# A change to a kernel

A Trainium2 kernel in raw Bass. Each change is traced through the code before it is run; then its result is given, and at the end why.

## The inputs

From the reference program:

~~~python
D_MODEL = 1024
BATCH = 1
SEQ = 1024
DEPTH = 1
PLE_DIM = 256
EXPAND = 2
D_MIX = EXPAND * D_MODEL
D_HGRN = D_MIX // 2
D_FOX = D_MIX - D_HGRN
HGRN_HEAD_DIM = 128
HGRN_HEADS = D_HGRN // HGRN_HEAD_DIM
FOX_HEAD_DIM = 64
FOX_HEADS = D_FOX // FOX_HEAD_DIM
HGRN_CHUNK = 32
FOX_BLOCK = 128
NORM_EPS = 1e-6
D_IN = 4 * D_HGRN + 4 * D_FOX + FOX_HEADS
SPLIT_POINTS = tuple(D_HGRN * j for j in range(1, 5)) + tuple(4 * D_HGRN + D_FOX * j for j in range(1, 5))
DEPTH_2 = 2
GRID_W = 64
CTX_LEN = 256
N_MIXERS = 2
HEAD_DIM = 64
N_HEADS = D_MODEL // HEAD_DIM
A_KV_HEADS = 4
A_GROUPS = N_HEADS // A_KV_HEADS
A_WINDOW = 128
A_BLOCK = 128
A_INNER = N_HEADS * HEAD_DIM
A_KV_DIM = A_KV_HEADS * HEAD_DIM
A_IN_DIM = 2 * A_INNER + 2 * A_KV_DIM
B_KH_MAX = 8
B_KW = 16
B_QW = 16
B_REG_W = 2 * B_KW
B_INNER = N_HEADS * HEAD_DIM
B_IN_DIM = 4 * B_INNER
ROPE_BASE = 10000.0
LN_EPS = 1e-5
NEG_INF = -1e30
DEEPNORM_ALPHA = (2.0 * DEPTH_2) ** 0.25
N_LAYERS_B = DEPTH_2 // 2
def setup_inputs(seed=0):
    out = dict(first_inputs(seed))
    for name, value in second_inputs(seed + 1).items():
        if name != "x":
            out[name + "_2"] = value
    return out
def setup_inputs(seed=0):
    import zlib
    import numpy as np
    out = dict(_drawn_inputs(seed))
    spreads = {}
    factors = {'b_ada_2': 8.0, 'a_sink_2': 45.56, 'b_rel_bias_2': 4.457, 'ctx_2': 2.828}
    for name, (base, spread) in spreads.items():
        noise = np.random.default_rng([zlib.crc32(name.encode()), seed]).standard_normal(out[name].shape)
        drawn = base * np.exp(spread * noise) if base else spread * noise
        out[name] = __import__('jax').numpy.asarray(drawn.astype(out[name].dtype))
    for name, factor in factors.items():
        out[name] = (out[name] * factor).astype(out[name].dtype)
    return out
~~~

## The kernel

This version passes the check below. Parts that the changes do not touch are left out, as marked.

~~~python
from contextlib import ExitStack
import numpy as np
import concourse.bass as bass
from concourse import mybir
F32 = mybir.dt.float32
F32R = mybir.dt.float32r
I32 = mybir.dt.int32
ALU = mybir.AluOpType
ACT = mybir.ActivationFunctionType
AX = mybir.AxisListType.X
ds = bass.ds
P = 128
T = 1024
D = 1024
C = 256
TC = T + C
KT = D // P
CH = 512
# ... lines 19 to 24 left out
GRID_W = 64
BIG = -1e30
EPS = 1e-6
LN_EPS = 1e-5
# ... lines 29 to 35 stand in the diff
U_OUT = U_FOX + 4 * PAIRS
U_PLE = U_OUT + 2 * KT
U_GATE = U_PLE + 2
U_A = U_GATE + KT
U_A_OUT = U_A + 20
U_B = U_A_OUT + KT
U_B_OUT = U_B + 4 * PAIRS
UNITS = U_B_OUT + KT
assert UNITS % 2 == 0
def build_program(nc, a):
    ctx = ExitStack()
    def sb(name, shape, dt=F32, at=None):
        return (at or ctx).enter_context(nc.sbuf_tensor(name, shape, dt))
    def sem(name):
        return ctx.enter_context(nc.semaphore(name))
    with ctx:
        ps = ctx.enter_context(nc.psum_tensor("ps", [P, 8 * CH], F32))
        def bank(b, n=1):
            return ps[:, b * CH:(b + n) * CH]
        h_dram = nc.dram_tensor("residual", [KT, P, TC], F32).ap()
        y_dram = nc.dram_tensor("y_parts", [2, 17, P, TC], F32).ap()
        consts = sb("consts", [P, K_END])
        vecs = sb("vecs", [P, V_END])
        ident = consts[:, K_ID:K_ID + P]
# ... lines 60 to 64 left out
        ones_mean = sb("ones_mean", [P, P])
        small = sb("small", [P, 8])
# ... lines 67 to 79 left out
        std = sb("std", [P, TC // P])
        stat_var = sem("stat_var")
# ... lines 82 to 91 left out
        def token_means(pe, src, cols, b, k, n=KT):
# ... lines 93 to 96 left out
        def broadcast_means(pe, src, cols, b, start, stop):
            for c in range(0, cols, CH):
                w = min(CH, cols - c)
                mm = pe.matmul(ps[:, b * CH + c:b * CH + c + w], ones_mean[:], src[:, c:c + w], start=start, stop=stop)
            return mm
        def token_variances(dve, cols, b, junk):
            for j in range(cols // P):
                t = slice(b * CH + j * P, b * CH + (j + 1) * P)
                ins = dve.tensor_tensor_reduce(junk[:, j * P:(j + 1) * P], ps[:, t], ident, 1.0, small[:, 0:1],
                                               ALU.mult, ALU.add, std[:, j:j + 1])
            ins.then_inc(stat_var, 1)
        def standard_deviations(act, cols, b, eps):
            n = cols // P
            src = std[:, 0:n] if b is None else ps[:, b * CH:b * CH + n]
            nc.scalar.activation(std[:, 0:n], src, ACT.Sqrt, bias=eps).then_inc(stat_sd, 1)
        def load_sqrt_table(act):
            nc.scalar.activation(small[:, 7:8], small[:, 1:2], ACT.Sqrt)
        def inverse_diagonals(dve, cols, diag, norm):
            n = cols // P
            dve.wait_ge(stat_sd, norm)
            dve.reciprocal(std[:, 0:n], std[:, 0:n])
            dve.drain()
            dve.scalar_tensor_tensor(diag[:, 0:cols].rearrange("p (j t) -> p j t", t=P),
                                     ident.unsqueeze(1).broadcast_to([P, n, P]), float(D),
                                     std[:, 0:n].unsqueeze(2).broadcast_to([P, n, P]), ALU.mult, ALU.mult
                                     ).then_inc(stat_diag, 1)
        def spread_rows(pe, cols, diag, b, norm, busy=0):
# ... lines 124 to 129 left out
        def project(pe, n, slot, hi, lo, chunks, done, tiles=range(KT), first=0, start=True, stop=True, last=True,
                    ready=None, tiles_outer=False, late=None):
            pe.wait_ge(w_ready, n + 1)
            steps = [(c, i) for c in range(len(chunks)) for i in range(len(tiles))]
            if tiles_outer:
                steps.sort(key=lambda s: s[1])
            for c, i in steps:
                cols, out, waits = chunks[c]
                if i == 0:
                    for s, v in waits:
                        pe.wait_ge(s, v)
                if ready and (c == 0):
                    pe.wait_ge(*ready(i))
                if late and c == 1 and i == len(tiles) - 1:
                    pe.wait_ge(*late)
                for p, (w, u) in enumerate(((whi, hi), (whi, lo), (wlo, hi))):
                    mm = pe.matmul(out, w(slot, tiles[i]), u[:, first + i, cols],
                                   start=start and i == 0 and p == 0,
                                   stop=stop and i == len(tiles) - 1 and p == 2)
                if i == len(tiles) - 1:
                    mm.then_inc(w_used if last and c == len(chunks) - 1 else done, 1)
        def stream_loads(sp):
            for s in range(2):
                sp.dma_start(raw[:, s, :], a["w_stream"][s]).then_inc(raw_loaded[s], 16)
# ... lines 154 to 425 left out
        def hgrn_act(act, after):
# ... lines 427 to 432 left out
            for step in [s for turn in H_TURNS for s in turn]:
                what, h = step[0], step[1] if len(step) > 1 else None
                if what == "E":
                    ch = step[1]
                    n, c = ch["head"], ch["c"]
                    src, cols = bank(ch["bank"]), slice(c * CH, (c + 1) * CH)
# ... lines 439 to 443 left out
                    elif ch["kind"] == "Q":
# ... lines 445 to 447 left out
                        ins = nc.scalar.activation(q_t[:, cols], src, ACT.Copy, scale=float(P) ** -0.5)
# ... lines 449 to 520 left out
        def hgrn_dve(dve, after):
# ... lines 522 to 535 left out
            def add_state(h, lv):
                add = ps[:, 6 * CH + lv * P:6 * CH + (lv + 1) * P]
# ... lines 538 to 845 left out
            def free(self, b):
                return [(self.shifted, PAIRS * self.NA)] + self.all_copied(PAIRS) + [(self.left, PAIRS * self.NB)]
# ... lines 848 to 863 left out
        class Flow:
# ... lines 865 to 1116 left out
            def free(self, b):
                return [[(self.shifted, self.count["S"]), (self.freed, self.count["G"]), (self.left, self.count["seg"]),
                         self.user[b] if b >= self.p_bank else None][b // 2]]
# ... lines 1120 to 1258 left out
            def dve(self, dve, steps, start, masks, evacuate, load):
                for step in steps:
                    if step[0] == "S":
# ... lines 1262 to 1268 left out
                        for i in range(len(rows[0])):
# ... lines 1270 to 1272 left out
                            for hd in range(2):
# ... lines 1274 to 1277 left out
                                ins = dve.tensor_tensor_reduce(
# ... lines 1279 to 1381 left out
        def fox_evacuate_act(act, ch):
            src, cols = fox.projected(ch), slice(ch["c0"], ch["c0"] + ch["n"])
# ... lines 1384 to 1402 left out
        def fox_evacuate_dve(dve, ch):
            src, cols = fox.projected(ch), slice(ch["c0"], ch["c0"] + ch["n"])
# ... lines 1405 to 1516 left out
        def out1_pe(pe):
            with pe.Fori(0, 2) as i:
                for r in range(2):
                    pe.wait_ge(y4_loaded[r], 16 * 16)
                    for m in range(4):
                        free = [(o_added, i * (m + 1))] + fox.free(2 * m) + fox.free(2 * m + 1)
# ... lines 1523 to 1561 left out
        def out1_dve(dve):
            dve.wait_ge(cond_set, 1)
            for what, n in OUT1_ORDER:
                if what == "pair":
                    dve.wait_ge(ada_loaded[n % 4], 16 * (n // 4 + 1))
                    for j in range(2):
                        w = ada_pair(n)[:, j, :]
                        for i, out in ((0, x_in[:, 1, :]), (1, w if n < 16 else x_in[:, 1, :])):
                            if i == 0 or n >= 16:
                                dve.drain()
                            ins = dve.tensor_tensor_reduce(out, w, cond[:, i, :], 1.0, small[:, 0:1], ALU.mult, ALU.add,
                                                           ada[:, 2 * n + j, i:i + 1])
                    ins.then_inc(ada_done, 1)
# ... lines 1575 to 1577 left out
                elif what == "low":
                    dve.wait_ge(p_hi_set, 1)
                    dve.tensor_tensor(p_lo, p_raw, p_hi.bitcast(F32), ALU.subtract).then_inc(p_lo_set, 1)
                else:
# ... lines 1582 to 1585 left out
                    dve.tensor_tensor(h_sb[:, n, :], bank(2 * m, 2), x_in[:, 0, :], ALU.add).then_inc(o_added, 1)
            dve.drain()
            modulation(dve, 1)
        def ple_pe(pe):
            pe.wait_ge(p_lo_set, 1)
            for half in range(2):
                for m in range(4):
                    j = 4 * half + m
                    free = [(ple_done, j - 1)] if j >= 2 else [(o_added, 5 + j)]
                    project(pe, U_PLE + half, half, p_hi, p_lo, two_chunks(2 * (m % 2), free), ple_chunk,
                            tiles=(2 * m, 2 * m + 1), last=m == 3)
        def gate_pe(pe):
            pe.wait_ge(ple_done, KT)
            with pe.Fori(0, KT // 2) as i:
                for m in range(2):
                    free = [(g_sig, i * 2 + (m - 1))] if m else [(g_sig, i * 2)]
                    project(pe, i * 2 + (U_GATE + m), m, r_hi, r_lo, two_chunks(2 * m, free), g_chunk,
                            ready=lambda k: (h_lo_set, k + 1))
        def ple_act(act):
            act.wait_ge(w_used, U_OUT + 12)
            for k in range(KT):
                act.wait_ge(o_added, k + 1)
                nc.scalar.copy(r_hi[:, k, :], h_sb[:, k, :]).then_inc(h_hi_set, 1)
            for m in range(KT):
                act.wait_ge(ple_chunk, 2 * (m + 1) - (m + 1) // 4)
                act.wait_ge(w_used, U_PLE + (m + 1) // 4)
                nc.scalar.copy(ple[:, m, :], bank(2 * (m % 2), 2)).then_inc(ple_done, 1)
            act.wait_ge(ada_done, PAIRS_ADA)
            act.dma_start(ctx_in[:], a["ctx_t"]).then_inc(ctx_loaded, 16)
            with act.Fori(0, KT // 2) as i:
                for m in range(2):
# ... lines 1617 to 1621 left out
                    nc.scalar.activation(sq4[:], h_sb[:, ds(i * 2 + m, 1), :].rearrange("p a t -> p (a t)"),
                                         ACT.Square).then_inc(n4_sq, 1)
        def ple_dve(dve):
            for k in range(KT):
# ... lines 1626 to 1628 left out
                dve.tensor_tensor(r_lo[:, k, :], h_sb[:, k, :], r_hi[:, k, :].bitcast(F32),
                                  ALU.subtract).then_inc(h_lo_set, 1)
            dve.wait_ge(ple_done, KT)
            dve.memset(acc4[:], 0.0)
            with dve.Fori(0, KT // 2) as i:
                for m in range(2):
# ... lines 1635 to 1638 left out
                    dve.tensor_tensor(row(h_sb), row(h_sb), sig[:, 0, :], ALU.add).then_inc(g_added, 1)
                    dve.wait_ge(n4_sq, i * 2 + (m + 1))
                    dve.tensor_tensor(acc4[:], acc4[:], sq4[:], ALU.add).then_inc(n4_acc, 1)
# ... lines 1642 to 1653 left out
        def store_h3(act):
            for k in range(KT):
                act.wait_ge(n4_h, k + 1)
                act.dma_start(h_dram[k, :, 0:T], h_sb[:, k, :]).then_inc(h_stored, 16)
            act.wait_ge(ctx_loaded, 16)
            act.dma_start(h_dram[:, :, T:TC].rearrange("k p t -> p k t"), ctx_in[:]).then_inc(h_stored, 16)
# ... lines 1660 to 1668 left out
        def scale_h3(dve):
            for k in range(KT):
                dve.scalar_tensor_tensor(h_sb[:, k, :], h_sb[:, k, :], vecs[:, V_FINAL + k:V_FINAL + k + 1],
                                         bank(6, 2), ALU.mult, ALU.mult).then_inc(n4_h, 1)
        class Layer:
            def __init__(self, l, name, n_out, cols, first=None, by_parts=False):
                self.by_parts = by_parts
                self.l, self.name, self.n_out, self.cols, self.base = l, name, n_out, cols, l * KT
                self.chunks = [(0, CH), (CH, CH), (T, C)][:3 if cols == TC else 2]
                area = ctx.enter_context(ExitStack())
                self.yh = sb(f"{name}_out_yh", [P, KT, cols], F32R, area)
                self.yl = sb(f"{name}_out_yl", [P, KT, cols], F32R, area)
                self.acc = sb(f"{name}_acc", [P, cols], at=area)
                self.res = sb(f"{name}_res", [P, 2, cols], at=area)
                sb(f"{name}_gate", [P, 2, 3], at=area)
                self.tmp = sb(f"{name}_tmp", [P, 1, cols], at=area)
                self.cond = sb(f"{name}_cond", [P, D], at=area)
# ... lines 1686 to 1708 stand in the diff
                         {0: list(waits), T: list(ctx_waits)}.get(t, [])) for t, n in self.chunks]
            def flat(self, b):
                return ps[:, b * CH:b * CH + self.cols]
            def load_parts(self, sp, mixer):
                sp.wait_ge(w_used, self.n_out)
                def load(k, cols, done):
                    for part, dst in ((0, self.yh), (1, self.yl)):
                        sp.dma_start(dst[:, k, cols].bitcast(F32), y_dram[part, k, :, cols]).then_inc(done, 16)
                sp.wait_ge(mixer.spilled, 32 * (mixer.turns0 + KT - 1))
                for k in range(KT - 1):
                    load(k, slice(0, self.cols), self.y_first)
                if self.by_parts:
                    sp.wait_ge(mixer.spilled_early, 32 * (mixer.early0 + len(mixer.early)))
                    for cols in mixer.early:
                        load(KT - 1, cols, self.y_early)
                sp.wait_ge(mixer.spilled, 32 * (mixer.turns0 + KT))
                load(KT - 1, mixer.late if self.by_parts else slice(0, self.cols), self.y_last)
            def pe(self, pe, mixer):
                last = (self.y_last, 32 * (self.l + 1))
# ... lines 1728 to 1753 stand in the diff
                def residual(i):
                    for m in range(2):
                        act.wait_ge(self.added, i * 2 + self.base)
                        act.dma_start(self.res[:, m, :], h_dram[i * 2 + m, :, 0:self.cols]).then_inc(self.res_loaded, 16)
# ... lines 1758 to 1763 left out
                    act.dma_start(self.rows[:], rows_dram).then_inc(rows_loaded, 16)
                if self.l == 0:
                    act.dma_start(self.cond[:], a["cond"][0:1, :].broadcast_to([P, D])).then_inc(cond_loaded, 16)
# ... lines 1767 to 1793 stand in the diff
                    if step == 0:
                        dve.wait_ge(cond_set, 2)
                    dve.wait_ge(ada_loaded[step // 2], 16 * (PAIRS_ADA // 4 + 1))
                    for j in range(2):
                        w = self.ada_w[:, 2 * (step % 2) + j, :]
                        dve.drain()
                        ins = dve.tensor_tensor_reduce(self.ada_x[:], w, self.cond[:], 1.0, small[:, 0:1], ALU.mult,
                                                       ALU.add, ada[:, 40 + 2 * step + j, 0:1])
                    ins.then_inc(ada_done, 1)
                    if step == 3:
# ... lines 1804 to 1811 stand in the diff
                    dve.wait_ge(self.res_loaded, 32 * i + (16 * self.base + 32))
                    if l == 1:
                        dve.wait_ge(rows_loaded, 16)
                        dve.scalar_tensor_tensor(self.res[:, m, :], self.res[:, m, :], vecs[:, V_LNG + k:V_LNG + k + 1],
                                                 self.rows[:], ALU.mult, ALU.mult)
                    parts = [slice(t, t + n) for t, n in self.chunks] if k == KT - 1 else [slice(0, self.cols)]
                    for part, cols in enumerate(parts):
                        last = part == len(parts) - 1
# ... lines 1820 to 1822 left out
                        chunks = (len(self.chunks) - 1) * k + min(part + 1, len(self.chunks) - 1) if len(parts) > 1 \
                            else (len(self.chunks) - 1) * (k + 1)
                        dve.wait_ge(self.chunk, chunks + 2 * self.base)
                        if last:
                            dve.wait_ge(w_used, self.n_out + k + 1)
                        for c, src in spans:
                            if c.start < T:
                                ins = dve.tensor_scalar(self.tmp[:, 0, c], src, gate[:, 0:1], gate[:, 2:3],
                                                        ALU.mult, ALU.add)
                            else:
                                ins = dve.tensor_scalar(self.tmp[:, 0, c], src, gate[:, 1:2], None, ALU.mult)
                        if last:
                            ins.then_inc(self.gated, 1)
                        dve.drain()
                        ins = dve.scalar_tensor_tensor(self.h[:, k, cols], self.res[:, m, cols], ALPHA,
# ... lines 1838 to 1856 stand in the diff
                    dve.scalar_tensor_tensor(self.h[:, k, 0:T], self.h[:, k, 0:T],
                                             vecs[:, V_LNG + 8 * self.l + k:V_LNG + 8 * self.l + k + 1],
                                             ps[:, 0:T], ALU.mult, ALU.mult).then_inc(self.normed, 1)
        class Modulated:
            def __init__(self, l, name, u, source, rows, first=None):
                self.l, self.u, self.source, self.rows = l, u, source, rows
                self.area = ctx.enter_context(ExitStack())
                self.hi = sb(f"{name}_u_hi", [P, KT, TC], F32R, self.area)
                self.lo = sb(f"{name}_u_lo", [P, KT, TC], F32R, self.area)
                self.base = l * 2 * KT
# ... lines 1867 to 1872 left out
            def ready(self, k):
# ... lines 1874 to 1878 left out
            def act(self, act, i):
                for k in range(KT):
                    s = i * KT + k
                    act.wait_ge(self.made, self.base + s + 1)
                    n = (T, C)[i]
                    nc.scalar.activation(self.hi[:, k, self.part(i)], self.u[:, s % 2, 0:n], ACT.Identity,
                                         bias=mod_shift[:, self.l, k, i:i + 1]).then_inc(self.hi_set, 1)
            def dve(self, dve, i):
                n = (T, C)[i]
                def low(k):
                    s = i * KT + k
                    dve.wait_ge(self.hi_set, self.base + s + 1)
                    dve.scalar_tensor_tensor(self.lo[:, k, self.part(i)], self.u[:, s % 2, 0:n],
                                             mod_shift[:, self.l, k, i:i + 1], self.hi[:, k, self.part(i)].bitcast(F32),
                                             ALU.add, ALU.subtract).then_inc(self.lo_set, 1)
                for k in range(KT):
# ... lines 1895 to 1897 left out
                    if rows is None:
                        ins = dve.tensor_scalar(u, self.source(k, i), g, None, ALU.mult)
                    else:
                        ins = dve.scalar_tensor_tensor(u, self.source(k, i), g, rows, ALU.mult, ALU.mult)
                    ins.then_inc(self.made, 1)
# ... lines 1903 to 1907 left out
        def window_block(b):
# ... lines 1909 to 1914 left out
            runs.append((CH, T, C))
            chunks = [(c * P, P, lo + c) for c in range(hi - lo)] + [(n + c * P, P, 8 + c) for c in range(2)]
            return {"b": b, "width": n + C + 1, "first": CH - n, "runs": runs, "chunks": chunks, "lat": n}
        ph6 = ctx.enter_context(ExitStack())
        rope = sb("rope", [P, 2, T], at=ph6)
# ... lines 1920 to 1925 stand in the diff
                       3 * P + C + 1, TC, TC, ph6)
        ph6.close()
        wa_vt = wa_v[:].rearrange("p j t -> p (j t)")
        wa_shuf = wa.silu[:, 0:T]
        a_loaded = sem("a_loaded")
# ... lines 1931 to 1938 left out
        def wa_chunks(pe, j, parts, waits=(), ready=None):
# ... lines 1940 to 1944 left out
            for k in range(KT):
                if ready:
                    pe.wait_ge(*ready(k))
                for i, c, b in parts:
                    t, n = layer_a.chunks[c]
                    for p, (w, u) in enumerate(((whi, mod_a.hi), (whi, mod_a.lo), (wlo, mod_a.hi))):
                        mm = pe.matmul(ps[:, b * CH + t:b * CH + t + n], w(i % 2, k), u[:, k, t:t + n],
                                       start=k == 0 and p == 0, stop=k == KT - 1 and p == 2)
                        if k == KT - 1 and p == 2:
                            mm.then_inc(w_used if c == 2 else wa.chunk, 1)
                        yield mm
        def wa_pe(pe):
# ... lines 1957 to 1963 left out
            for j in range(2):
# ... lines 1965 to 1976 left out
                for g in range(4):
# ... lines 1978 to 1984 left out
                    wa.pe(pe, it, [wa_k2a[g // 2]] * 2, [wa_k2b[g // 2]] * 2, [(wa_v, rows_of(g // 2))] * 2,
                          {("S", 0): [(a_lo, j * 5 + (g + 2))],
                           ("S", 1): [(a_g, it + 1)]}, nxt)
# ... lines 1988 to 1993 stand in the diff
                def copied(i, b, scale=1.0, to=wa.y[:]):
                    act.wait_ge(wa.chunk, j * 20 + 2 * (i + 1))
                    act.wait_ge(w_used, j * 10 + (U_A + i + 1))
                    return nc.scalar.activation(to, layer_a.flat(b), ACT.Copy, scale=scale
# ... lines 1998 to 2003 left out
                for kk in range(2):
                    for half in range(2):
                        ins = nc.scalar.copy(wa_k2a[kk][rows_of(half), :], wa.y[rows_of(kk), :])
                ins.then_inc(a_hi, 1)
                act.wait_ge(a_vt, j + 1)
                nc.scalar.copy(wa_v[:], ps[:, 3 * CH:3 * CH + TC].rearrange("p (j t) -> p j t", t=P)).then_inc(a_vc, 1)
                act.wait_ge(a_lo, j * 5 + 1)
                for g in range(4):
# ... lines 2012 to 2016 left out
                    for hd in range(2):
                        ins = nc.scalar.copy(wa.q2[hd][rows_of(hd), :], wa.y[rows_of(hd), :])
                    ins.then_inc(a_hi, 1)
                    for c, (t, n) in enumerate(layer_a.chunks):
                        if c < 2:
                            act.wait_ge(wa.chunk, j * 20 + (2 * (3 + 2 * g) + c + 1))
                        else:
                            act.wait_ge(w_used, j * 10 + (U_A + 4 + 2 * g))
                        ins = nc.scalar.activation(wa.silu[:, t:t + n], ps[:, 3 * CH + t:3 * CH + t + n], ACT.Silu)
                    ins.then_inc(a_g, 1)
# ... lines 2027 to 2033 stand in the diff
                def rotate(i, n, it):
                    dve.drain()
                    dve.wait_ge(wa.turned, it * wa.NG)
# ... lines 2037 to 2040 left out
                    dve.tensor_tensor(wa.y[:, 0:T], wa.y[:, 0:T], rope[:, 0, :], ALU.mult)
                    dve.tensor_tensor(wa_shuf, wa_shuf, rope[:, 1, :], ALU.mult)
                    dve.drain()
                    dve.tensor_tensor(wa.y[:, 0:T], wa.y[:, 0:T], wa_shuf, ALU.add).then_inc(a_turned, 1)
                rotate(1, j * 8, j * 4)
                dve.wait_ge(a_hi, j * 5 + 1)
                for kk in range(2):
                    r = rows_of(kk)
                    for half in range(2):
                        ins = dve.tensor_tensor(wa_k2b[kk][rows_of(half), :], wa.y[r, :],
                                                wa_k2a[kk][r, :].bitcast(F32), ALU.subtract)
                ins.then_inc(a_lo, 1)
                for g in range(4):
# ... lines 2054 to 2056 left out
                    for hd in range(2):
                        r = rows_of(hd)
                        ins = dve.tensor_tensor(wa.q2[hd][rows_of(1 - hd), :], wa.y[r, :],
                                                wa.q2[hd][r, :].bitcast(F32), ALU.subtract)
                    ins.then_inc(a_lo, 1)
                    dve.drain()
                    def masks(u):
# ... lines 2064 to 2070 stand in the diff
                    dve.wait_ge(h_stored, 16 * (KT + 1))
                    wa.dve(dve, it, lambda nm: dve.tensor_copy(nm, head_sink[:].unsqueeze(1).broadcast_to([P, 10, 2])),
                           masks)
                    wa.finish_dve(dve, it)
        mod_a.area.close()
        layer_a = Layer(0, "la", U_A_OUT, TC)
        mod_b = Modulated(1, "nb", layer_a.u, lambda k, i: layer_a.h[:, k, T:TC] if i else layer_a.h[:, k, 0:T],
                          lambda i: ps[:, T:TC] if i else ps[:, 0:T], mod_a)
# ... lines 2079 to 2097 left out
        layer_b = Layer(1, "lb", U_B_OUT, T, layer_a, by_parts=True)
# ... lines 2099 to 2119 left out
        def nb_act(act):
            def evacuate(act, ch):
                src, cols = nb.projected(ch), slice(ch["c0"], ch["c0"] + ch["n"])
                if ch["kind"] == "Q":
                    act.wait_ge(nb.scored, ch["scored"])
                    nc.scalar.activation(nb.q_hi[:, cols], src, ACT.Copy, scale=HD ** -0.5).then_inc(nb.high_out, 1)
                elif ch["kind"] == "K":
                    act.wait_ge(nb.scored, ch["scored"])
                    nc.scalar.copy(nb.k_hi[0][:, cols], src).then_inc(nb.high_out, 1)
                elif ch["kind"] == "V":
                    nc.scalar.copy(nb.vt[:, cols], src).then_inc(nb.act_out, 1)
                else:
                    nc.scalar.copy(nb.silu[:, cols], src).then_inc(nb.act_out, 1)
# ... lines 2133 to 2161 left out
        def nb_dve(dve):
            def evacuate(dve, ch):
                src, cols = nb.projected(ch), slice(ch["c0"], ch["c0"] + ch["n"])
                if ch["kind"] == "Q":
                    dve.wait_ge(nb.high_out, ch["out"][1])
                    dve.scalar_tensor_tensor(nb.q_lo[:, cols], src, HD ** -0.5, nb.q_hi[:, cols].bitcast(F32),
                                             ALU.mult, ALU.subtract).then_inc(nb.dve_out, 1)
                elif ch["kind"] == "K":
                    dve.wait_ge(nb.high_out, ch["out"][1])
                    dve.tensor_tensor(nb.k_lo[0][:, cols], src, nb.k_hi[0][:, cols].bitcast(F32),
                                      ALU.subtract).then_inc(nb.dve_out, 1)
            def masks(it, s, hd):
                if s["blk"]["mid"]:
                    return [(0, CH, nb_mid[:, hd, 0:CH])] if s["piece"] == 0 else [(CH, P + C, nb_mid[:, hd, CH:])]
                c0 = (s["blk"]["first_row"] + 6) * GRID_W
                return [(0, CH, nb_bias[:, hd, c0:c0 + CH])] if s["piece"] == 0 else [(CH, C, nb_mid[:, hd, NEAR_W:])]
            nb.dve(dve, nb.lead, None, masks, evacuate, nb_tables)
            dve.wait_ge(b_stored, 16 * KT)
            for steps in nb.turns:
                nb.dve(dve, steps, lambda it, hd: nb_top[:], masks, evacuate, nb_tables)
        b_stored = sem("b_stored")
        rows_saved = sem("rows_saved")
        rows_stored = sem("rows_stored")
        rows_loaded = sem("rows_loaded")
        rows_dram = nc.dram_tensor("inverse_rows", [P, T], F32).ap()
        out_stored = sem("out_stored")
        def store_rows(act):
            act.wait_ge(mod_b.made, mod_b.base + KT)
            nc.scalar.copy(layer_a.rows, ps[:, 0:T]).then_inc(rows_saved, 1)
            act.drain()
            act.dma_start(rows_dram, layer_a.rows).then_inc(rows_stored, 16)
        def store_b(act):
            for k in range(KT):
                act.wait_ge(layer_b.normed, k + 1)
                nc.scalar.activation(layer_b.h[:, k, :], layer_b.h[:, k, :], ACT.Identity,
                                     bias=vecs[:, V_LNB + KT + k:V_LNB + KT + k + 1])
                act.drain()
                act.dma_start(a["out"][k], layer_b.h[:, k, :]).then_inc(out_stored, 16)
            act.wait_ge(out_stored, 16 * KT)
        block = ctx.enter_context(nc.Block())
        @block.sync
        def _(sp):
            for i in range(4):
                sp.dma_start(x_sb[:, 2 * i:2 * i + 2, :], a["x_t"][:, 2 * i:2 * i + 2, :]).then_inc(x_loaded[i], 16)
            stream_loads(sp)
            sp.dma_start(vecs[:], a["vecs"]).then_inc(loaded, 16)
            sp.dma_start(consts[:], a["consts"]).then_inc(loaded, 16)
            stream_loads_to(sp, 2, U_OUT + 2)
            load_hgrn_parts(sp)
            stream_loads_to(sp, U_OUT + 2, U_A_OUT + 2)
            layer_a.load_parts(sp, wa)
            stream_loads_to(sp, U_A_OUT + 2, U_B_OUT + 2)
            layer_b.load_parts(sp, nb)
            stream_loads_to(sp, U_B_OUT + 2, UNITS)
        @block.gpsimd
        def _(pool):
            stream_splits(pool)
        @block.scalar
        def _(act):
            norm1_act(act)
            hgrn_act(act, fox_lead_act)
# ... lines 2223 to 2273 left out
    cols = w[:, c0:c0 + width]
    if cols.shape[1] < width:
        cols = np.concatenate([cols, np.zeros((w.shape[0], width - cols.shape[1]), w.dtype)], 1)
    return cols.reshape(-1, P, width).transpose(1, 0, 2).reshape(P, -1)
def lay_out(x, p, norm_w, w_in, fox_fb, hgrn_gn, hgrn_lb_logits, w_out, w_ple, w_ple_gate, final_norm_w,
# ... lines 2279 to 2309 left out
    levels = np.concatenate(levels + [np.eye(P, dtype=bool)], 1)
    consts = np.zeros((P, K_END), np.float32)
    consts[:, K_ID:K_ID + P] = np.eye(P)
    masks = np.zeros((P, 2, T), np.float32)
# ... lines 2314 to 2320 stand in the diff
    first = np.clip(qc - 8, 0, GRID_W - 16)
    consts[:, K_COL:K_COL + GRID_W] = np.where((kc[None] >= first[:, None]) & (kc[None] < first[:, None] + 16), 0.0, BIG)
    consts[:, K_ROW + 8] = np.where(second == 0, BIG, 0.0)
    consts[:, K_ROW] = np.where(second == 1, BIG, 0.0)
    consts[:, K_ROW + 9] = BIG
    rows = np.arange(-6, 8)[None, :, None] - second[:, None, None] + 7
    rel_bias = b_rel_bias_2[0][:, rows, np.clip(kc[None, None] - qc[:, None, None] + 15, 0, 30)].reshape(16, P, -1)
    t = np.arange(T)
# ... lines 2329 to 2331 left out
    for part in range(4):
        ang = angles[part % 2]
        for b, sign in ((0, -1.0), (1, 1.0)):
            r = slice(32 * part + 16 * b, 32 * part + 16 * b + 16)
            rope[r, 0] = np.cos(ang)
            rope[r, 1] = sign * np.sin(ang)
    vecs = np.concatenate([_tiles(norm_w[0]), _tiles(hgrn_gn[0]), _tiles(final_norm_w),
                           _tiles(ln_g_2.reshape(-1)), _tiles(ln_b_2.reshape(-1)), _tiles(b_ada_2.reshape(-1)),
                           _tiles(hgrn_lb_logits[0])], 1)
    lay = lambda v: np.ascontiguousarray(v)
    return {
# ... lines 2343 to 2348 stand in the diff
        "w_ada": lay(w_ada_2.reshape(2, D, 24, P).transpose(0, 2, 3, 1).reshape(ADA_UNITS, P, D)),
        "p_t": lay(p[0, 0].T.reshape(2, P, T).transpose(1, 0, 2)),
        "ctx_t": lay(ctx_2[0].T.reshape(KT, P, C).transpose(1, 0, 2)),
# ... lines 2352 to 2367 left out
~~~

## The check

Each version is built for the chip and then run in the instruction-level simulator with its race detector on. The run must end, and the outputs must be finite and agree with the reference within bounds. A version can fail by a data race, a semaphore race, a deadlock, NaN or inf, wrong values, a read of memory that it has not written, or a refusal by the build. The simulator fills memory that was never written with NaN and refuses most reads of bytes that still belong to an earlier tile. The race detector takes semaphore waits and drains, with what follows from them, as order. Queue order serves between TensorE's matmuls and transposes, except in the row-tile case below; on another engine it does not order a compute instruction's write after an earlier compute instruction's read, whatever the distance. It also counts as data races, when nothing orders them, two engines on one PSUM bank and 32-partition quadrant, reads included; two matmuls from different row tiles of one tiling mode into one bank and quadrant; and two Pool instructions in which different Q7 cores both read or both write the same 16 partitions, the cores being counted from each operand's start partition. A wait on an engine's compute instruction covers its earlier compute instructions. Most reads of SBUF or PSUM bytes last written under another tensor's name are refused, padding included.

## Change 1, to the kernel above

~~~diff
--- before.py
+++ after.py
@@ -29,7 +29,8 @@
 ALPHA = (2.0 * 2) ** 0.25
 ADA_UNITS = 48
 V_NORM, V_GN, V_FINAL, V_LNG, V_LNB, V_BADA, V_LB, V_END = 0, 8, 16, 24, 40, 56, 104, 112
-K_ID, K_TRI, K_WIN, K_COL, K_ROW, K_END = 0, 128, 256, 256 + 640, 256 + 640 + 64, 256 + 640 + 64 + 10
+K_ID, K_TRI, K_COL, K_ROW, K_END = 0, 128, 256, 256 + 64, 256 + 64 + 10
+WIN = 3 * P + 256
 U_HGRN = 0
 U_FZ = U_HGRN + 4 * HG
 U_FOX = U_FZ + 2
@@ -1686,23 +1687,32 @@
                 self.ada_w = sb(f"{name}_ada_w", [P, 4, D], at=area)
                 self.ada_x = sb(f"{name}_ada_x", [P, D], at=area)
                 self.rows = sb(f"{name}_rows", [P, T], at=area) if l else self.ada_w[:, 3, :]
-                sb(f"{name}_gap", [P, 2 * 256], at=area)
-                self.u = sb(f"{name}_u", [P, 2, T], at=area)
+                if l:
+                    sb(f"{name}_gap", [P, 2 * 256], at=area)
+                self.t2 = sb(f"{name}_t2", [P, 2, cols], at=area)
+                self.u = self.t2[:, :, 0:T]
                 self.h = sb(f"{name}_h", [P, KT, cols], at=area)
+                self.acc2 = sb(f"{name}_acc2", [P, cols], at=area)
+                self.c_ctx = sb(f"{name}_c_ctx", [P, C], at=area)
+                self.c_tok = sb(f"{name}_c_tok", [P, cols // P], at=area)
+                self.d_tok = sb(f"{name}_d_tok", [P, cols // P], at=area)
                 area.close()
                 area = ctx.enter_context(ExitStack())
-                self.sq = sb(f"{name}_sq", [P, 2, cols], at=area)
                 self.diag = sb(f"{name}_diag", [P, cols], at=area)
                 area.close()
                 for what in () if first else ("y_first", "y_early", "y_last", "res_loaded", "chunk", "gated", "added", "summed",
-                                              "mean_sum", "centred", "sq_set", "sq_sum", "normed"):
+                                              "mean_sum", "centred", "early_mean", "early_copied", "early_set",
+                                              "early_sq", "last_summed", "squared", "token_sum", "normed"):
                     self.sems[what] = sem(f"layer_{what}")
                 s = self.sems
                 self.y_first, self.y_early, self.y_last = s["y_first"], s["y_early"], s["y_last"]
                 self.res_loaded = s["res_loaded"]
                 self.chunk, self.gated, self.added, self.summed = s["chunk"], s["gated"], s["added"], s["summed"]
-                self.mean_sum, self.centred, self.sq_set = s["mean_sum"], s["centred"], s["sq_set"]
-                self.sq_sum, self.normed = s["sq_sum"], s["normed"]
+                self.mean_sum, self.centred, self.normed = s["mean_sum"], s["centred"], s["normed"]
+                self.early_mean, self.early_copied = s["early_mean"], s["early_copied"]
+                self.early_set, self.early_sq = s["early_set"], s["early_sq"]
+                self.last_summed, self.squared, self.token_sum = s["last_summed"], s["squared"], s["token_sum"]
+                self.early0, self.parts0 = (KT - 1 + 3, 3) if l else (0, 0)
             sems = {}
             def span(self, b, waits=(), ctx_waits=()):
                 return [(slice(t, t + n), ps[:, b * CH + t:b * CH + t + n],
@@ -1728,26 +1738,39 @@
                 def ready(k):
                     return (self.y_first, 32 * (KT - 1) * (self.l + 1)) if k < KT - 1 else (
                         (self.y_early, 32 * len(mixer.early)) if self.by_parts else last)
-                with pe.Fori(0, KT // 2) as i:
-                    for m in range(2):
-                        free = [w for b in (range(3) if m == 0 else range(3, 8)) for w in mixer.free(b)]
-                        project(pe, i * 2 + (self.n_out + m), m, self.yh, self.yl,
-                                self.span(3 * m, free + [(self.gated, i * 2 + (self.base + m))]), self.chunk,
-                                ready=ready, tiles_outer=m == 0 and not self.by_parts,
-                                late=last if self.by_parts else None)
-                pe.wait_ge(self.summed, (KT - 1) * (self.l + 1))
+                for k in range(KT):
+                    m = k % 2
+                    free = [w for b in (range(3) if m == 0 else range(3, 8)) for w in mixer.free(b)]
+                    project(pe, self.n_out + k, m, self.yh, self.yl,
+                            self.span(3 * m, free + [(self.gated, self.base + k)]), self.chunk,
+                            ready=ready, tiles_outer=m == 0 and not self.by_parts,
+                            late=last if self.by_parts else None)
+                    if k == 2:
+                        pe.wait_ge(self.added, self.base + 1)
+                        if self.cols == TC:
+                            broadcast_means(pe, self.h[:, 0, T:TC], C, 6, True, True).then_inc(self.early_mean, 1)
+                    if k == 3:
+                        pe.wait_ge(self.early_copied, 1)
+                        broadcast_means(pe, self.h[:, 0, 0:T], T, 6, True, True).then_inc(self.early_mean, 1)
                 pe.wait_ge(self.gated, 1 + self.base + KT - 1)
-                broadcast_means(pe, self.acc, self.cols, 0, True, False)
-                pe.wait_ge(self.added, self.base + KT)
-                broadcast_means(pe, self.h[:, KT - 1, :], self.cols, 0, False, True).then_inc(self.mean_sum, 1)
-                pe.wait_ge(self.gated, 1 + self.base + KT)
-                for k in range(KT):
-                    pe.wait_ge(self.sq_set, self.base + k + 1)
-                    broadcast_means(pe, self.sq[:, k % 2, :], self.cols, 3, k == 0, k == KT - 1
-                                    ).then_inc(self.sq_sum, 1)
+                parts = self.chunks
+                for p, (t, n) in enumerate(parts):
+                    pe.wait_ge(self.last_summed, self.parts0 + p + 1)
+                    self.token_sums(pe, self.acc, t, n, 0)
+                    if p == len(parts) - 1:
+                        pe.wait_ge(self.gated, 1 + self.base + KT)
+                        broadcast_means(pe, self.acc, self.cols, 3, True, True).then_inc(self.mean_sum, 1)
+                    pe.wait_ge(self.squared, self.parts0 + p + 1)
+                    mm = self.token_sums(pe, self.acc2, t, n, 1)
+                mm.then_inc(self.token_sum, 1)
                 spread_rows(pe, self.cols, self.diag, 0, 3 + self.l, 18)
                 if self.l == 0:
                     keep_busy(pe, 6, 10)
+            def token_sums(self, pe, src, t, n, b):
+                for j in range(t // P, (t + n) // P):
+                    mm = pe.matmul(ps[:, b * CH + j:b * CH + j + 1], src[:, j * P:(j + 1) * P], ones_mean[:, 0:1],
+                                   start=True, stop=True)
+                return mm
             def act(self, act, mixer):
                 for s, v in mixer.quiet():
                     act.wait_ge(s, v)
@@ -1767,27 +1790,37 @@
                     next_ada(0)
                     act.wait_ge(cond_loaded, 48)
                     nc.scalar.activation(self.cond[:], self.cond[:], ACT.Silu).then_inc(cond_set, 1)
+                def squares(j, cols=slice(0, self.cols), n=0):
+                    act.wait_ge(self.early_set, self.early0 + j + n + 1)
+                    buf = self.t2[:, j % 2, cols]
+                    nc.scalar.activation(buf, buf, ACT.Square).then_inc(self.early_sq, 1)
                 residual(1)
                 if self.l == 0:
+                    act.wait_ge(self.early_mean, 1)
+                    nc.scalar.copy(self.c_ctx[:], ps[:, 6 * CH:6 * CH + C]).then_inc(self.early_copied, 1)
                     next_ada(1)
                 residual(2)
+                for j in range(5):
+                    squares(j)
                 residual(3)
+                squares(5)
                 if self.l == 0:
                     act.wait_ge(ada_done, PAIRS_ADA + 4)
                     load_bias(act, 0)
-                for k in range(KT):
-                    act.wait_ge(self.centred, self.base + k + 1)
-                    if k >= 2:
-                        act.wait_ge(self.sq_sum, self.base + k - 1)
-                    nc.scalar.activation(self.sq[:, k % 2, :], self.h[:, k, :], ACT.Square).then_inc(self.sq_set, 1)
-                    if self.l == 0:
-                        act.dma_start(h_dram[k, :, 0:T], self.h[:, k, 0:T]).then_inc(b_stored, 16)
+                squares(6)
+                for p, (t, n) in enumerate(self.chunks):
+                    squares(KT - 1, slice(t, t + n), p)
                 load_sqrt_table(act)
                 act.wait_ge(stat_var, 2 + self.l)
                 standard_deviations(act, self.cols, None, small[:, 2:3])
+                if self.l == 0:
+                    for k in range(KT):
+                        act.wait_ge(self.centred, self.base + k + 1)
+                        act.dma_start(h_dram[k, :, 0:T], self.h[:, k, 0:T]).then_inc(b_stored, 16)
             def dve(self, dve, meanwhile=None):
                 l = self.l
                 dve.memset(self.acc[:], 0.0)
+                dve.memset(self.acc2[:], 0.0)
                 if l == 0:
                     dve.drain().then_inc(self.gated, 1)
                 def dot_gates(step):
@@ -1804,8 +1837,32 @@
                         dve.drain()
                         dve.tensor_tensor(gates[:, 1, :, 0], ada[:, 40:48, 0], vecs[:, V_BADA + 40:V_BADA + 48], ALU.add)
                         dve.drain()
+                def from_centre(j, cols=slice(0, self.cols)):
+                    dve.drain()
+                    buf = self.t2[:, j % 2, :]
+                    lat = slice(cols.start, min(cols.stop, T))
+                    if lat.stop > lat.start:
+                        ins = dve.scalar_tensor_tensor(buf[:, lat], ps[:, 6 * CH + lat.start:6 * CH + lat.stop], -8.0,
+                                                       self.h[:, j, lat], ALU.mult, ALU.add)
+                    if cols.stop > T:
+                        ins = dve.scalar_tensor_tensor(buf[:, T:TC], self.c_ctx[:], -8.0, self.h[:, j, T:TC],
+                                                       ALU.mult, ALU.add)
+                    ins.then_inc(self.early_set, 1)
+                def add_square(j, cols=slice(0, self.cols), n=0):
+                    dve.wait_ge(self.early_sq, self.early0 + j + n + 1)
+                    dve.drain()
+                    return dve.tensor_tensor(self.acc2[:, cols], self.acc2[:, cols], self.t2[:, j % 2, cols], ALU.add)
+                def centre_tokens():
+                    dve.wait_ge(self.early_mean, 2 + l)
+                    for j in range(self.cols // P):
+                        src = ps[:, 6 * CH + j * P:6 * CH + (j + 1) * P] if j < T // P else \
+                            self.c_ctx[:, j * P - T:(j + 1) * P - T]
+                        dve.tensor_tensor_reduce(self.t2[:, 1, j * P:(j + 1) * P], src, ident, 8.0, small[:, 0:1],
+                                                 ALU.mult, ALU.add, self.c_tok[:, j:j + 1])
                 for k in range(KT):
                     i, m = k // 2, k % 2
+                    if k == KT - 1:
+                        add_square(KT - 2)
                     gate = gates[:, l, k, :]
                     if l == 0 and k in (2, 3, 5, 6):
                         dot_gates((2, 3, 5, 6).index(k))
@@ -1838,19 +1895,56 @@
                                                        self.tmp[:, 0, cols], ALU.mult, ALU.add)
                         if last:
                             ins.then_inc(self.added, 1)
+                        if k == KT - 1:
+                            dve.drain()
+                            dve.tensor_tensor(self.acc[:, cols], self.acc[:, cols], self.h[:, k, cols], ALU.add
+                                              ).then_inc(self.last_summed, 1)
+                            from_centre(k, cols)
+                            if part == 0:
+                                add_square(k, cols).then_inc(self.squared, 1)
                     if k < KT - 1:
                         dve.drain()
                         dve.tensor_tensor(self.acc[:], self.acc[:], self.h[:, k, :], ALU.add).then_inc(self.summed, 1)
+                    if k == 3:
+                        centre_tokens()
+                        from_centre(0)
+                        from_centre(1)
+                        add_square(0)
+                        add_square(1)
+                    elif k == 4:
+                        from_centre(2)
+                        from_centre(3)
+                        add_square(2)
+                        from_centre(4)
+                        add_square(3)
+                        add_square(4)
+                    elif k == 5:
+                        from_centre(5)
+                        add_square(5)
+                    elif k == 6:
+                        from_centre(6)
+                for p, (t, n) in list(enumerate(self.chunks))[1:]:
+                    add_square(KT - 1, slice(t, t + n), p).then_inc(self.squared, 1)
+                def centre(k):
+                    dve.tensor_tensor(self.h[:, k, :], self.h[:, k, :], self.flat(3), ALU.subtract
+                                      ).then_inc(self.centred, 1)
                 dve.drain()
                 dve.wait_ge(self.mean_sum, l + 1)
-                for k in range(KT):
-                    dve.tensor_tensor(self.h[:, k, :], self.h[:, k, :], self.flat(0), ALU.subtract
-                                      ).then_inc(self.centred, 1)
+                for k in range(2):
+                    centre(k)
+                n = self.cols // P
+                dve.wait_ge(self.token_sum, l + 1)
+                dve.tensor_tensor(self.d_tok[:], ps[:, 0:n], self.c_tok[:], ALU.subtract)
+                dve.drain()
+                dve.tensor_tensor(self.d_tok[:], self.d_tok[:], self.d_tok[:], ALU.mult)
+                dve.drain()
+                dve.tensor_tensor(std[:, 0:n], ps[:, CH:CH + n], self.d_tok[:], ALU.subtract).then_inc(stat_var, 1)
+                centre(2)
+                inverse_diagonals(dve, self.cols, self.diag, 3 + l)
+                for k in range(3, KT):
+                    centre(k)
                 if meanwhile:
                     meanwhile(dve)
-                dve.wait_ge(self.sq_sum, self.base + KT)
-                token_variances(dve, self.cols, 3, self.diag)
-                inverse_diagonals(dve, self.cols, self.diag, 3 + l)
                 dve.wait_ge(stat_row, 3 + l)
             def scale(self, dve):
                 for k in range(KT):
@@ -1920,6 +2014,7 @@
         wa_k2a = [sb(f"wa_k2a{i}", [P, TC], F32R, ph6) for i in range(2)]
         wa_k2b = [sb(f"wa_k2b{i}", [P, TC], F32R, ph6) for i in range(2)]
         wa_v = sb("wa_v", [P, 10, P], at=ph6)
+        wa_win = sb("wa_win", [P, WIN], at=ph6)
         nsink = sb("nsink", [P, 16], at=ph6)
         head_sink = sb("head_sink", [P, 2], at=ph6)
         wa = Attention("wa", [window_block(b) for b in range(10)], [[0, 1, 2, 3], [4, 5, 6, 7], [8, 9]],
@@ -1988,6 +2083,7 @@
                     run(nxt)
         def load_tables(act):
             act.dma_start(rope[:], a["rope"]).then_inc(a_loaded, 16)
+            act.dma_start(wa_win[:], a["win"]).then_inc(a_loaded, 16)
             act.dma_start(nsink[:], a["a_sink"].broadcast_to([P, 16])).then_inc(a_loaded, 16)
         def wa_act(act):
             for j in range(2):
@@ -2027,7 +2123,7 @@
                     wa.act(act, it)
                     wa.finish_act(act, it, it, TC)
         def wa_dve(dve):
-            dve.wait_ge(a_loaded, 32)
+            dve.wait_ge(a_loaded, 48)
             dve.tensor_scalar(nsink[:], nsink[:], -1.0, None, ALU.mult)
             dve.drain().then_inc(a_set, 1)
             with dve.Fori(0, 2) as j:
@@ -2064,7 +2160,7 @@
                         blk = wa.blocks[u // 2]
                         b, n, w = blk["b"], blk["lat"], blk["width"]
                         dve.tensor_copy(wa.l[:, u % 3, w - 1:w], head_sink[:, u % 2:u % 2 + 1])
-                        win = consts[:, K_WIN:K_WIN + 3 * P + C]
+                        win = wa_win
                         if b == 7:
                             return [(0, n, win[:, 0:n]), (n, C, win[:, 3 * P:])]
                         return [(0, n + C, win[:, 3 * P - n:])]
@@ -2314,7 +2410,7 @@
     masks[:, 0, :levels.shape[1]] = levels
     masks[:, 1] = (np.arange(T) % HGRN_CHUNK != 0)
     consts[:, K_TRI:K_TRI + P] = np.where(s[None] > s[:, None], BIG, 0.0)
-    win = consts[:, K_WIN:K_WIN + 640]
+    win = np.zeros((P, WIN), np.float32)
     win[:, 0:P] = np.where(s[None] < s[:, None], BIG, 0.0)
     win[:, 2 * P:3 * P] = np.where(s[None] > s[:, None], BIG, 0.0)
     qc, kc, second = s % GRID_W, np.arange(GRID_W), s // GRID_W
@@ -2343,6 +2439,7 @@
         "w_stream": lay(np.stack(units)),
         "vecs": lay(vecs),
         "consts": consts,
+        "win": win,
         "hgrn_masks": masks,
         "fox_fb": lay(fox_fb[0][:, None]),
         "cond": lay(np.concatenate([c_2, c_ctx_2[None]])),
~~~

### Trace

1. Hunks in order.
   - Constants: K_WIN leaves `consts`, which becomes 330 columns. WIN = 640.
   - Layer buffers: `t2` [P,2,cols] with `u` a view of it; `acc2`, `c_ctx`, `c_tok`, `d_tok` added; `sq` dropped; `diag` moves to the area start. New semaphores early_*, last_summed, squared, token_sum.
   - `pe`: Fori unrolled, early mean in banks 6-7, `token_sums` into banks 0 and 1, mean into bank 3 up.
   - `act`: squares run on `t2`; h_dram stores moved after the standard deviations.
   - `dve`: from_centre, add_square, centre_tokens, and a reordered tail with `centre(3..7)` after `inverse_diagonals`.
   - `wa_win`: own tensor and DMA, a_loaded 32 to 48; host side supplies "win".

2. `wa_win`. It is 640 columns, written by the DMA that adds 16. Three DMAs give 48, and `dve.wait_ge(a_loaded, 48)` needs them all. The mask slices reach 640 at most. Closed.

3. Space. For layer a, gap 2048 + u 8192 equals t2 2·1280·4 = 10240, so `h` keeps its offset. Growth is acc2 5120 + c_ctx 1024 + 40 + 40 = 6224 bytes; consts give back 2560. The total cannot be formed, because the sizes of the weight buffers are left out. What lies under `acc2` in the mixer phase is left out too.

4. Early mean. Can the count on `early_mean` mislead layer 1? Layer 0 adds at k=2 (1) and k=3 (2); layer 1 adds only at k=3 (3). DVE waits for 2 + l, i.e. 2 and 3. Bank 6 is overwritten at k=3 after `early_copied` 1, which follows ACT's copy into c_ctx. `h[:,0]` is covered by `added` base+1. Banks 6-7 were freed by the k=1 list, range(3, 8). Holds.

5. Does the square exchange deadlock?
   - DVE k=3: from_centre(0) and (1) raise early_set to 2, then add_square(0) needs early_sq 1. ACT must first pass residual(2), which needs added 4. That was raised earlier in k=3.
   - k=4: sets 3 and 4, square 2, set 5, squares 3 and 4. Buffer 0 is reused for j=4 only after add_square(2) and a drain.
   - k=5: residual(3) needs added 6, already raised before from_centre(5).
   - k=6: ada_done +4 comes from dot_gates at its start.
   - k=7: add_square(6) comes first, then the parts give early_set 8, 9, 10. Layer 1 starts at early0 = 10, and parts0 = 3 matches three parts.
   No cycle.

6. `token_sums`. PE waits for gated 1+base+7, which is 8 for layer 0 and 16 for layer 1; with the initial increment this means the k=6 read of banks 0-2 is over. It writes column j of banks 0 and 1 while DVE reads banks 3-5. Each group is one matmul with start=True, so cleared bits lose no sum. The mean goes to bank 3 after gated 1+base+8. Formula: the mean square about c minus (mean-c)². The factor 8.0 matches an h0 mean taken over one tile of eight. Sound.

7. Next comes `spread_rows(pe, self.cols, self.diag, 0, 3 + self.l, 18)`. DVE reads `ps[:, 0:n]` in bank 0 after token_sum. The body, with its busy matmuls, is left out. The bank these use cannot be read here, so nothing is concluded from it.

8. DVE tail. `add_square` of the last part is followed by a drain, then mean_sum, then centre(0) and (1). d_tok has drains between its steps, and the std write increments stat_var. centre(2) follows, then `inverse_diagonals`, whose internal drain covers centre(0..2). Its last instruction increments stat_diag.

9. Then the new loop `for k in range(3, KT): centre(k)` issues five instructions that read and write `h[:, 3..7, :]`. The old tail had all eight centrings before token_variances and the drain inside `inverse_diagonals`. What covers these five now? After them comes `meanwhile`, if given, and `dve.wait_ge(stat_row, 3 + l)`. stat_row comes from PE once the diagonals are ready. That chain starts at stat_diag, attached to the instruction before centre(3), so it says nothing of centre(3..7).

10. Does `centred` close it? In layer 0 ACT waits for it before the h_dram DMAs. Nothing printed brings that back to DVE ahead of the next reads. In layer 1 ACT has no wait on `centred` at all, since its store block is under `if self.l == 0`.

11. Consumer for layer 1: `scale`, printed whole. It issues `dve.scalar_tensor_tensor(self.h[:, k, 0:T], self.h[:, k, 0:T], ...)` for k = 0..7 with no drain. For k=3: centre(3), centre(4..7), the stat_row wait, scale(0..2), scale(3). The last reads bytes that centre(3) wrote and writes bytes that centre(3) read. Trips 5 and 7 have the same distance of seven instructions between. k=0..2 are closed by the drain in step 8.

12. Is queue order enough? The check says that on an engine other than TensorE it does not order a write after an earlier read, whatever the distance. The Trainium skill's Vector engine page also says the pipeline flush between DVE operations is not a data-visibility fence, and that same-engine read-after-write needs a semaphore. So the distance does not close it. The caller line between `layer_b.dve` and `scale` is left out; the old tail needed no drain there.

13. In layer 0 the reader is mod_b's `scalar_tensor_tensor(u, self.source(k, i), ...)` on `layer_a.h`, with the lines before it left out. Its u writes into `t2` are covered by the drain in inverse_diagonals after the last add_square.

14. Weighing. Counts, banks and arithmetic hold; space and the busy bank stay unseen. The removed ordering of centre(3..7) before the scaling of `h` is visible, and it would be met on every schedule. The forecast is a data race on `h` in SBUF between DVE instructions. A hidden drain at the caller is the chief thing that would spare it.

Verdict before the run: it fails with a data race (chance of passing: 27 in 100).

### Result

The version failed with a data race.

~~~text
RaceCondition: Single-core race (core 0)
READ(lb_h) without proper synchronization with prior op WRITE(lb_h) which is DVE instruction #3870, but this READ is only synchronized with DVE instructions through #3869.
Prior Instruction I-29959 : DVE TensorTensor out=[dt.float32@lb_h_set+3072:[[8192, 128], [1, 1024]]] in=[dt.float32@lb_h_set+3072:[[8192, 128], [1, 1024]], dt.float32@ps_set+1536:[[4096, 128], [1, 1024]]] op=AluOpType.subtract  update:S[layer_centred]++1
Current Instruction I-29968 : DVE TensorScalarPtr out=[dt.float32@lb_h_set+3072:[[8192, 128], [1, 1024]]] in=[dt.float32@lb_h_set+3072:[[8192, 128], [1, 1024]], dt.float32@vecs_set+35:[[112, 128], [1, 1]], dt.float32@ps_set:[[4096, 128], [1, 1024]]] op0=AluOpType.mult reverse0=False op1=AluOpType.mult reverse1=False apply_transpose=False is_tensor_scalar_addr=False is_scalar_tensor_tensor=True is_tensor_tensor_scan=False negate_second_output=False  update:S[layer_normed]++1
~~~

## Trying a fix

Steps 9 and 11 found this fault. DVE #3870 is layer 1's `centre(3)` at `lb_h_set+3072`; the current READ is `scale` at k=3, `vecs_set+35`. Synchronization through #3869 stops just before it. One drain ahead of the `stat_row` wait serves both layers' trailing centrings.

~~~diff
--- before.py
+++ after.py
@@ -1946,4 +1946,5 @@
                 if meanwhile:
                     meanwhile(dve)
+                dve.drain()
                 dve.wait_ge(stat_row, 3 + l)
             def scale(self, dve):
~~~

The drain follows all five late centrings and precedes `scale`, so both its reads and its writes of `h` are ordered. It changes no semaphore count and takes no space; `stat_diag` is raised earlier, so PE can still supply `stat_row`. Layer 0 gains the same order. What remains is a fault hidden until now in the final scaling, the stores or the values from the new variance formula; that seems a small risk. Chance of passing: 88 in 100.

The patched version passed the check.

The pass confirms that the drain orders the late centrings before the scaling; the patched version was not run on a chip. The patch supplies real order and cures the fault. It keeps `centre(3..7)` behind `inverse_diagonals`. The failing run went through layer 0 without it, and the message names `lb_h`. A drain at the head of `scale` would be another place for layer 1; it was not run.

## Why change 1 failed

The deciding rule is the checker's: waits and drains, with what follows from them, count as order, and DVE queue distance does not. In the passing kernel all eight centrings came before `token_variances` and the drain inside `inverse_diagonals`, which protected every row of `h`.

On a chip, the Trainium skill's Vector engine page measured stale same-engine reads between consecutive operations, and one intervening DVE operation removed them. Seven stand between here, so by that measurement only the checker objects. A chip run of this kernel: not run.

The trace in hindsight. Steps 8, 9 and 11 decided it, and they hold. Recounted, four centrings and three scalings stand between the pair: seven, as step 11 says.

Steps 3, 7, 11, 12 and 13 rested in part on left-out lines. The failing result settles the doubt about a hidden drain between `layer_b.dve` and `scale`: none covers the pair. The build reached simulation, so space did not refuse it, and the pass of the patched version shows that the busy matmuls of step 7 raise no fault in the check. The report names `lb_h` and not `la_h`. In layer 0 the wait on `hi_set` in `low` follows an increment of `made` that comes after the centrings, which may already order `la_h`; the lines that call `low` are left out. Step 12 cites the page as saying that a same-engine read-after-write needs a semaphore. The page gives that as the compiler's treatment, and among the remedies measured on trn2 it also names one intervening DVE operation.

To carry over. When instructions of an engine other than TensorE are moved behind the one that signals another engine, check that a later drain or wait still covers them before the same engine accesses those bytes again, if either access is a write. The wait for the other engine's reply covers only the signalling instruction and those before it.
